# A change to a kernel

A Trainium2 kernel in raw Bass. Each change is traced through the code before it is run; then its result is given, and at the end why.

## The inputs

From the reference program:

~~~python
D_MODEL = 2048
BATCH = 1
SEQ = 256
DEPTH = 4
N_MIXERS = 3
ROPE_THETA = 10000.0
EPS = 1e-6
NEG = -1e30
DA_QK_DIM = 128
DA_V_DIM = 2 * DA_QK_DIM
DA_HEADS = D_MODEL // DA_V_DIM
DA_WIDTH = DA_HEADS * DA_V_DIM
DA_QBLOCK = 128
DA_IN = 2 * DA_HEADS * DA_QK_DIM * 2 + DA_WIDTH + DA_WIDTH
SW_HEAD_DIM = 64
SW_Q_HEADS = D_MODEL // SW_HEAD_DIM
SW_KV_HEADS = SW_Q_HEADS // 8
SW_GROUP = SW_Q_HEADS // SW_KV_HEADS
SW_WIDTH = SW_Q_HEADS * SW_HEAD_DIM
WINDOW = 128
SW_IN = SW_WIDTH + 2 * SW_KV_HEADS * SW_HEAD_DIM + SW_WIDTH
ML_HEADS = 8
ML_V_DIM = D_MODEL // ML_HEADS
ML_QK_DIM = ML_V_DIM // 2
ML_WIDTH = ML_HEADS * ML_V_DIM
ML_CHUNK = 64
ML_IN = 2 * ML_HEADS * ML_QK_DIM + ML_WIDTH + ML_WIDTH + 2 * ML_HEADS + ML_WIDTH
N_A = (DEPTH + 2) // 3
N_B = (DEPTH + 1) // 3
N_C = DEPTH // 3
kernel_name = "hybrid_diffattn_swa_sink_mlstm_gated"
_drawn_inputs = setup_inputs
def setup_inputs(seed: int = 0) -> dict:
    key = jax.random.key(seed)
    ks = jax.random.split(key, 16)
    f32 = jnp.float32
    nrm = lambda k, shape, s: jax.random.normal(k, shape, f32) * s
    x = jax.random.normal(ks[0], (BATCH, SEQ, D_MODEL), f32)
    positions = jnp.broadcast_to(jnp.arange(SEQ, dtype=jnp.int32), (BATCH, SEQ))
    norm_g = 1.0 + nrm(ks[1], (DEPTH, D_MODEL), 0.02)
    final_g = 1.0 + nrm(ks[2], (D_MODEL,), 0.02)
    da_w_in = nrm(ks[3], (N_A, D_MODEL, DA_IN), D_MODEL ** -0.5)
    da_w_out = nrm(ks[4], (N_A, DA_WIDTH, D_MODEL), DA_WIDTH ** -0.5)
    da_lambda = nrm(ks[5], (N_A, 4, DA_QK_DIM), 0.1)
    da_subln_g = 1.0 + nrm(ks[6], (N_A, DA_V_DIM), 0.02)
    sw_w_in = nrm(ks[7], (N_B, D_MODEL, SW_IN), D_MODEL ** -0.5)
    sw_w_out = nrm(ks[8], (N_B, SW_WIDTH, D_MODEL), SW_WIDTH ** -0.5)
    sw_sinks = nrm(ks[9], (N_B, SW_Q_HEADS), 0.5)
    ml_w_in = nrm(ks[10], (N_C, D_MODEL, ML_IN), D_MODEL ** -0.5)
    ib = nrm(ks[11], (N_C, ML_HEADS), 0.1)
    fb = 3.0 + nrm(ks[12], (N_C, ML_HEADS), 0.5)
    ml_b_gates = jnp.concatenate([ib, fb], axis=-1)
    ml_w_out = nrm(ks[13], (N_C, ML_WIDTH, D_MODEL), ML_WIDTH ** -0.5)
    ml_norm_g = 1.0 + nrm(ks[14], (N_C, ML_V_DIM), 0.02)
    return {"x": x, "positions": positions, "norm_g": norm_g, "final_g": final_g,
            "da_w_in": da_w_in, "da_w_out": da_w_out, "da_lambda": da_lambda, "da_subln_g": da_subln_g,
            "sw_w_in": sw_w_in, "sw_w_out": sw_w_out, "sw_sinks": sw_sinks,
            "ml_w_in": ml_w_in, "ml_b_gates": ml_b_gates, "ml_w_out": ml_w_out, "ml_norm_g": ml_norm_g}
def setup_inputs(seed=0):
    import zlib
    import numpy as np
    out = dict(_drawn_inputs(seed))
    spreads = {}
    factors = {'final_g': 2.766, 'da_subln_g': 4.482, 'sw_sinks': 5.723, 'ml_norm_g': 8.0}
    for name, (base, spread) in spreads.items():
        noise = np.random.default_rng([zlib.crc32(name.encode()), seed]).standard_normal(out[name].shape)
        drawn = base * np.exp(spread * noise) if base else spread * noise
        out[name] = __import__('jax').numpy.asarray(drawn.astype(out[name].dtype))
    for name, factor in factors.items():
        out[name] = (out[name] * factor).astype(out[name].dtype)
    return out
~~~

## The kernel

This version passes the check below. Parts that the changes do not touch are left out, as marked.

~~~python
import math
from contextlib import ExitStack
import numpy as np
import concourse.bass as bass
from concourse import mybir
P = 128
F32 = mybir.dt.float32
F32R = mybir.dt.float32r
I32 = mybir.dt.int32
ALU = mybir.AluOpType
ACT = mybir.ActivationFunctionType
AX_X = mybir.AxisListType.X
D = 2048
S = 256
T = S // P
KC = D // P
JW = 512
PAIRS = KC // 2
RING = 8
LAG = 4
# ... lines 21 to 25 left out
LAYERS = [("da", 0), ("sw", 0), ("ml", 0), ("da", 1)]
NL = len(LAYERS)
# ... lines 28 to 31 left out
BLK = 3 * P
# ... lines 33 to 35 left out
DA = dict(q_evac=11, q_T=10, q_copy=14, k_evac=19, k_T=18, k_copy=22, v_evac=27,
# ... lines 37 to 45 left out
COUNTS = {
    "tp_0":      ((0, 0, 4), (0, 4, 4), (0, 6, 4), (2, 3, 4)),
    "tp_1":      ((0, 0, 4), (0, 4, 4), (0, 6, 4), (3, 3, 4)),
    "sc_0":      ((0, 0, 0), (0, 3, 0), (0, 8, 0), (2, 2, 0)),
    "sc_1":      ((2, 0, 0), (0, 3, 0), (0, 5, 0), (2, 2, 0)),
    "t_hi":      ((0, 0, 16), (0, 4, 16), (0, 2, 16), (0, 4, 16)),
    "x_sq":      ((0, 0, 8), (0, 0, 8), (0, 0, 8), (0, 0, 8)),
    "roped":     ((0, 0, 0), (0, 4, 0), (2, 2, 0), (0, 0, 0)),
    "k_staged":  ((0, 0, 0), (0, 0, 0), (0, 1, 0), (0, 0, 0)),
    "v_staged":  ((0, 0, 0), (0, 0, 0), (0, 1, 0), (0, 0, 0)),
# ... lines 56 to 61 stand in the diff
    "g_scaled":  ((0, 0, 0), (0, 0, 0), (0, 2, 0), (0, 0, 0)),
    "ot_done":   ((0, 0, 0), (0, 0, 0), (0, 2, 0), (0, 0, 0)),
    "p_whole":   ((0, 0, 0), (0, 0, 0), (0, 0, 0), (0, 2, 0)),
    "p_lo":      ((0, 0, 0), (0, 0, 0), (0, 0, 0), (0, 2, 0)),
# ... lines 66 to 76 left out
def _bases():
    kinds = ["start"] + [k for k, _ in LAYERS]
    out = {}
    for name, by_kind in COUNTS.items():
        at, n = {}, 0
        for l, kind in enumerate(kinds):
# ... lines 83 to 92 left out
def in_iter(l, name, i, n):
    head, per, _ = _counts(l, name)
    return i * per + (BASE[name][l] + head + n)
# ... lines 96 to 100 left out
    for kind, _ in LAYERS:
# ... lines 102 to 111 left out
def emptied(l, j, i=0):
# ... lines 113 to 115 left out
    step = 2 * sum(w == who for w in EMPTIED_BY[LOOP0[l]:LOOP0[l] + per]) if in_loop else 0
    return who, i * step + 2 * sum(w == who for w in EMPTIED_BY[:j + 1])
class Own:
    def __init__(self, eng, sem):
        self.eng, self.sem, self.n, self.more = eng, sem, 0, 0
    def step(self, instruction):
        instruction.then_inc(self.sem, 1)
        self.n += 1
    def wait(self):
        self.eng.wait_ge(self.sem, self.more + self.n)
    def enter(self, i, per):
        self.at, self.per = self.n, per
        self.more = (i - 1) * per
    def leave(self):
        assert self.n - self.at == self.per, (self.n - self.at, self.per)
# ... lines 131 to 137 stand in the diff
    def __init__(self, l, phase, i, idx):
        self.l, self.kind, self.phase, self.i, self.idx = l, LAYERS[l][0], phase, i, idx
        self.period = PAIRS * ITER_JOBS[self.kind]
        self.first = isinstance(i, int)
        self.start = l == 0 and phase == "iter" and self.first
    def due(self, when):
        if self.phase == "iter" and when == self.idx:
            return self.i
        if self.phase == "iter" and when == self.idx + self.period and not self.first:
            return self.i - 1
        if self.phase == "out" and when == self.idx + self.period:
            return ITERS - 1
        return None
# ... lines 151 to 155 left out
def walk(eng, l, pair, own=None, who=None):
    kind = LAYERS[l][0]
# ... lines 158 to 174 left out
def build(nc, x, positions, norm_g, final_g, da_w_in, da_w_out, da_lambda, da_subln_g, sw_w_in, sw_w_out,
          sw_sinks, ml_w_in, ml_b_gates, ml_w_out, ml_norm_g, freqs, out):
    ctx = ExitStack()
    with ctx:
        def sb(name, shape, dt=F32):
            return ctx.enter_context(nc.sbuf_tensor(name, shape, dt))
        def sem(name):
            return ctx.enter_context(nc.semaphore(name))
# ... lines 183 to 187 left out
        qs, gs = (sb(n, [P, T, JW]) for n in ("qs", "gs"))
# ... lines 189 to 196 left out
        scr = sb("scr", [P, 8, BLK])
        scr_flat = scr[:].rearrange("p a b -> p (a b)")
# ... lines 199 to 204 left out
        mask_causal, mask_da, mask_sw = masks[:, P:2 * P], masks[:, 0:2 * P], masks[:, 2 * P:4 * P]
# ... lines 206 to 217 left out
        row_max, neg_max_t = sb("row_max", [P, 8, T]), sb("neg_max_t", [P, 8, T])
# ... lines 219 to 230 left out
        F_t = sb("F_t", [P, 3, 8])
        rcol = sb("rcol", [P, 3, 8])
        PAD = 64
        m_end = sb("m_end", [8, 1])
# ... lines 235 to 249 stand in the diff
                            for own, other in ((p_hi, v_hi), (p_lo, v_lo)))
        v_both = v_hi[:, 2 * BLK:2 * BLK + 2 * P].rearrange("p (t n) -> p t n", t=T)
        th_rows = th[:].rearrange("p t (c n) -> p (t c) n", c=2)
# ... lines 253 to 261 stand in the diff
        gate_rows = th[0:32, 0, 0:S]
        def bank(name):
            return ctx.enter_context(nc.psum_tensor(name, [P, 512], F32))
        acc = [[bank(f"acc{b}{t}") for t in range(T)] for b in range(2)]
        tp = [bank(f"tp{b}") for b in range(2)]
        sc = [bank(f"sc{b}") for b in range(2)]
        def ml_values(h, t):
            return (sc if t == 0 else tp)[h][:, 0:VW]
# ... lines 270 to 274 left out
        full = {n: sem(n + "_full") for n in ("tp_0", "tp_1", "sc_0", "sc_1")}
        free = {n: sem(n + "_free") for n in ("tp_0", "tp_1", "sc_0", "sc_1")}
        sig = {n: sem(n) for n in COUNTS if n not in full}
# ... lines 278 to 280 left out
        scores_seen = sem("scores_seen")
# ... lines 282 to 292 left out
        def scale_col(l, c2):
            kind, j = LAYERS[l]
            at = NL * KC + {"da": 2 * j, "ml": 4}.get(kind, 0) + c2
            return None if kind == "sw" else gcol[:, at:at + 1]
        @block.sync
        def _(sp):
            def load_x(n):
                cols = slice(JW * n, JW * n + JW)
                sp.dma_start(xres[:, :, cols], x[0, :, cols].rearrange("(t p) n -> p t n", p=P)).then_inc(x_in[n], 16)
# ... lines 302 to 314 left out
            def load_x0(c):
                cols = slice(S * c, S * c + S)
                sp.dma_start(xres[:, :, cols], x[0, :, cols].rearrange("(t p) n -> p t n", p=P)).then_inc(x0_in[c], 16)
# ... lines 318 to 385 left out
        def _(pool):
            own = Own(pool, pool_own)
            def select(ap, compare, fill, base, step, channel):
                pool.affine_select(out=ap, in_=ap, compare_op=compare, fill=fill, base=base,
                                   pattern=[[step, P]], channel_multiplier=channel).then_inc(consts, 1)
            own.step(pool.memset(ident[:], 0.0))
            own.wait()
# ... lines 393 to 401 left out
            own.wait()
# ... lines 403 to 407 left out
            def inverse_root(to, ms, ss, width):
                n = ms.shape[1]
                own.step(pool.tensor_tensor(ms, ss, inv_width[width][:, 0:n], ALU.mult))
                own.wait()
                own.step(pool.tensor_tensor(ms, ms, eps_t[:, 0:n], ALU.add))
                own.wait()
                return pool.tensor_tensor(to, ms, half_pow[:, 0:n], ALU.pow)
            for l in range(NL):
# ... lines 416 to 418 left out
                pool.tensor_scalar(rstd_half[:], rstd[:], 0.5, 0.0, ALU.mult, ALU.add).then_inc(rstd_ready, 1)
# ... lines 420 to 441 left out
        def _(act):
# ... lines 443 to 447 left out
            def start_up(idx):
# ... lines 449 to 459 left out
                if idx == 30:
                    act.wait_ge(wg_in, 16)
                    act.activation(wg_hi, wg_raw[:], ACT.Copy).then_inc(tables, 1)
# ... lines 463 to 485 left out
            def x_half_turned_hi(l, n, b):
                at = KC * (l + 1) + 4 * n + 2 * b
                cols = [gcol[:, at + c2:at + c2 + 1] for c2 in range(2)]
# ... lines 489 to 491 left out
            act.activation(junk_x[:, 0:1], ident[:, 0:1], ACT.Copy).then_inc(act_started, 1)
            act.wait_ge(free["sc_1"], 1)
# ... lines 494 to 497 left out
            def evac(l, J, i, b, dst, heads=None):
                act.wait_ge(pairs_done, PAIRS * (J + 1))
                act.wait_ge(rstd_ready, 2 * l + 2)
                for t in range(T):
# ... lines 502 to 504 left out
                    act.activation(dst[:, t], src, ACT.Copy, scale=rstd[:, t:t + 1]).then_inc(act_emptied, 1)
            def v_evac(l, J, i, b, dst, heads=None):
                act.wait_ge(pairs_done, PAIRS * (J + 1))
                act.wait_ge(rstd_ready, 2 * l + 2)
                for t in range(T):
# ... lines 510 to 512 left out
                    act.activation(dst[:, t], src, ACT.Copy, scale=rstd[:, t:t + 1]).then_inc(sig["v_hi"], 1)
# ... lines 514 to 518 left out
            def take(dst, name, b_ap, index):
                act.wait_ge(full[name], index + 1)
                act.activation(dst, b_ap, ACT.Copy).then_inc(free[name], 1)
            def exps(l, i, m, slot):
                scale = (128 if LAYERS[l][0] == "da" else 64) ** -0.5
                act.wait_ge(sig["neg_max"], in_iter(l, "neg_max", i, m + 1))
                for t in range(T):
                    cols = slice(0, P) if t == 0 else slice(P, BLK)
                    act.activation(scr[:, slot, cols], scr[:, slot, cols], ACT.Exp, bias=neg_max_t[:, slot, t:t + 1],
                                   scale=scale, accum_out=exp_sum[:, slot, t:t + 1]).then_inc(sig["exp_done"], 1)
            def squares(l, i, h, scale=None):
                ml = LAYERS[l][0] == "ml"
                act.wait_ge(full[f"sc_{h}"], in_iter(l, f"sc_{h}", i, 2 if ml else 3))
                if ml:
                    act.wait_ge(full[f"tp_{h}"], in_iter(l, f"tp_{h}", i, 2))
                for t in range(T):
# ... lines 535 to 537 left out
                    act.activation(junk_o[:], ml_values(h, t)[:, 0:S] if ml else sc[h][:, S * t:S * t + S], ACT.Square,
# ... lines 539 to 542 left out
                          index, [scale_col(l, 0), scale_col(l, 1)])
            def side_da(w, l):
                def job(i, j):
                    return LOOP0[l] + 4 * i + j
                par = LOOP0[l] % 2
# ... lines 548 to 558 stand in the diff
                    if (i := w.due(DA["softmax"] + m)) is not None:
                        exps(l, i, m, m)
                for h in range(2):
                    if (i := w.due(DA["p_copy"][h])) is not None:
                        act.wait_ge(full[f"tp_{h}"], in_iter(l, f"tp_{h}", i, 3))
                        act.activation(p_hi[:, h, :], tp[h][:, 0:BLK], ACT.Copy).then_inc(sig["p_hi"], 1)
                for h in range(2):
                    if (i := w.due(DA["ssq"][h])) is not None:
                        squares(l, i, h)
                if (i := w.due(DA["g_tanh"])) is not None:
                    tanh_half(l, job(i, 3), i, 1 - par, th)
                if (i := w.due(DA["o_split"])) is not None:
                    for b in range(2):
                        o_turned_hi(l, i, b, in_iter(l, f"tp_{b}", i, 3))
            def side_sw(w, l):
# ... lines 574 to 576 left out
                if (i := w.due(SW["v_stage"])) is not None:
                    wait_emptied(act, l, JOB0[l])
                    act.wait_ge(full["sc_1"], in_iter(l, "sc_1", i, 0))
                    act.activation(v_both[:, :, 0:64], ks[:, :, bass.ds(64 * i + S, 64)], ACT.Copy).then_inc(sig["v_hi"], 1)
                if (i := w.due(SW["q_evac"])) is not None:
# ... lines 582 to 588 stand in the diff
                        for a in range(2):
                            act.activation(q_part(True, b, a), q_turned(b, a), ACT.Copy).then_inc(sig["split_hi"], 1)
                for h in range(8):
                    if (i := w.due(SW["softmax"] + h)) is not None:
                        exps(l, i, h, h)
                    if (i := w.due(SW["p_copy"] + h)) is not None:
                        b, g = h % 2, h // 2
                        if b == 0:
                            act.wait_ge(full["sc_1"], in_iter(l, "sc_1", i, g))
                        act.wait_ge(full[f"tp_{b}"], in_iter(l, f"tp_{b}", i, 2 + g))
                        act.activation(sw_p_hi[g % 2][:, b, :], tp[b][:, 0:BLK], ACT.Copy).then_inc(sig["p_hi"], 1)
# ... lines 600 to 608 left out
            def side_sw_first(w, l):
                for g in range(4):
                    if (i := w.due(SW["o_sum"][g])) is not None:
                        act.wait_ge(full["sc_1"], in_iter(l, "sc_1", i, 2 + g))
                        if g or not isinstance(i, int) or i:
                            act.wait_ge(free["sc_1"], in_iter(l, "sc_1", i, 1 + g))
# ... lines 615 to 622 left out
            def side_ml(w, l):
# ... lines 624 to 626 left out
                if w.phase == "iter" and w.first:
# ... lines 628 to 639 left out
                    if w.idx == 17:
                        act.wait_ge(full["tp_1"], in_head(l, "tp_1", 3))
                        act.activation(exp_nm[:], tp[1][:, 0:16].rearrange("p (t h) -> p t h", t=T), ACT.Exp, scale=-1.0)\
                           .then_inc(free["tp_1"], 1)
# ... lines 644 to 651 left out
                for h in range(2):
                    if (i := w.due(ML["decay"][h])) is not None:
                        act.wait_ge(sig["decay_arg"], in_iter(l, "decay_arg", i, h + 1))
                        act.activation(scr[:, h, :], scr[:, h, :], ACT.Exp, scale=-1.0).then_inc(sig["exp_done"], 1)
                for h in range(2):
                    if (i := w.due(ML["weigh"][h])) is not None:
                        act.wait_ge(sig["p_whole"], in_iter(l, "p_whole", i, h + 1))
                        act.activation(p_hi[:, h, :], scr[:, 2 + h, :], ACT.Copy).then_inc(sig["p_hi"], 1)
# ... lines 660 to 676 left out
            def pair(w, j0, i, j, p):
# ... lines 678 to 693 left out
                act.activation(w_hi[:, q:q + 2, :], raw[:, q:q + 2, :], ACT.Copy).then_inc(hi_ready, 1)
# ... lines 695 to 701 left out
            for t in range(T):
                act.wait_ge(rstd_ready, 2 * NL + t + 1)
                for n in (1, 2):
                    part = xres[:, t, JW * n:JW * n + JW]
                    act.activation(part, part, ACT.Copy, scale=rstd[:, t:t + 1]).then_inc(y_act, 1)
# ... lines 707 to 709 left out
        def _(pe):
# ... lines 711 to 739 left out
            def three(out_ap, k_hi, k_lo, m_hi, m_lo, start, stop):
                pe.matmul(out_ap, k_hi, m_hi, start=start, stop=False)
                pe.matmul(out_ap, k_hi, m_lo, start=False, stop=False)
                return pe.matmul(out_ap, k_lo, m_hi, start=False, stop=stop)
# ... lines 744 to 748 left out
            def mixed(h, index):
# ... lines 750 to 752 left out
                _, last = weighted(sc[h][:, 0:S], sc[h][:, S:2 * S], h, va, vb)
                last.then_inc(full[name], 1)
            def side_da(w, l):
                if (i := w.due(DA["q_T"])) is not None:
                    pe.wait_ge(sig["roped"], in_iter(l, "roped", i, 2))
                    turn_eight(lambda t: qs[:, t, :], [in_iter(l, f"tp_{b}", i, 0) for b in range(2)])
                if (i := w.due(DA["k_T"])) is not None:
                    pe.wait_ge(sig["roped"], in_iter(l, "roped", i, 4))
                    turn_eight(lambda t: ks[:, t, :], [in_iter(l, f"tp_{b}", i, 1) for b in range(2)])
                for m in range(4):
                    if (i := w.due(DA["score"] + m)) is not None:
                        for b in range(2):
# ... lines 765 to 772 stand in the diff
                        fill_wait(f"tp_{h}", in_iter(l, f"tp_{h}", i, 2))
                        for c in range(3):
                            turn(tp[h][:, P * c:P * c + P], scr[:, 2 * h, P * c:P * c + P], f"tp_{h}" if c == 2 else None)
                    if (i := w.due(DA["pv"][h])) is not None:
                        pe.wait_ge(free[f"tp_{h}"], in_iter(l, f"tp_{h}", i, 3))
                        wait_emptied(pe, l, LOOP0[l] + 2, i)
                        mixed(h, in_iter(l, f"sc_{h}", i, 2))
                if (i := w.due(DA["o_T"])) is not None:
                    for b in range(2):
                        pe.wait_ge(free[f"sc_{b}"], in_iter(l, f"sc_{b}", i, 3))
                    turn_eight(lambda t: gs[:, t, :], [in_iter(l, f"tp_{b}", i, 3) for b in range(2)])
            def side_sw(w, l):
                if (i := w.due(SW["k_T"])) is not None:
                    pe.wait_ge(sig["k_staged"], in_iter(l, "k_staged", i, 1))
                    fill_wait("sc_1", in_iter(l, "sc_1", i, 0))
# ... lines 788 to 793 left out
                for g in range(4):
                    if (i := w.due(SW["pv"][g])) is not None:
# ... lines 796 to 798 left out
                        fill_wait("sc_1", in_iter(l, "sc_1", i, 1 + g))
                        oT = sc[1][:].rearrange("p (a n) -> p a n", a=2)
                        hi, lo = sw_p_hi[g % 2], sw_p_lo[g % 2]
                        pe.matmul(oT, v_both[:, 0, :], hi[:, :, 0:S], start=True, stop=False)
                        pe.matmul(oT, v_both[:, 0, :], lo[:, :, 0:S], start=False, stop=False)
                        pe.matmul(oT[:, :, P:S], v_both[:, 1, :], hi[:, :, S:BLK], start=False, stop=False)
                        pe.matmul(oT[:, :, P:S], v_both[:, 1, :], lo[:, :, S:BLK], start=False, stop=True)\
                          .then_inc(full["sc_1"], 1)
                for h in range(8):
                    if (i := w.due(SW["score"] + h)) is not None:
                        b = h // 4
                        if h == 0:
                            pe.wait_ge(free["sc_1"], in_iter(l, "sc_1", i, 1))
                        if h % 4 == 0:
                            pe.wait_ge(sig["split_lo"], in_iter(l, "split_lo", i, b + 1))
                        if h % 4 == 1:
# ... lines 815 to 824 stand in the diff
                        pe.wait_ge(sig["exp_done"], in_iter(l, "exp_done", i, 2 * h + 2))
                        fill_wait(f"tp_{b}", in_iter(l, f"tp_{b}", i, 1 + h // 2))
                        for c in range(3):
                            turn(tp[b][:, P * c:P * c + P], scr[:, h, P * c:P * c + P], f"tp_{b}" if c == 2 else None)
                for b in range(2):
                    if (i := w.due(SW["g_T"][b])) is not None:
                        pe.wait_ge(sig["g_scaled"], in_iter(l, "g_scaled", i, b + 1))
                        fill_wait(f"tp_{b}", in_iter(l, f"tp_{b}", i, 5))
                        for c in range(2):
                            for t in range(T):
                                turn(tp[b][:, S * c + P * t:S * c + P * t + P],
                                     gs[:, t, P * (2 * b + c):P * (2 * b + c) + P], f"tp_{b}" if c + t == 2 else None)
            def gates(w, l):
                if w.idx == 2:
# ... lines 839 to 843 left out
                    m.then_inc(full["tp_0"], 1)
                if w.idx == 4:
                    pe.wait_ge(free["tp_0"], in_head(l, "tp_0", 1))
                    for t in range(T):
                        m = pe.matmul(tp[1][:, 16 * t:16 * t + 16], gate_rows[:, P * t:P * t + P], fold[:], start=True, stop=True)
                    m.then_inc(full["tp_1"], 1)
                if w.idx == 7:
# ... lines 851 to 853 left out
                    pe.matmul(tp[1][:, 16:24], ones[:], lf[:, 0, :], start=True, stop=True).then_inc(full["tp_1"], 1)
# ... lines 855 to 916 left out
            def pair(w, j0, i, j, p):
# ... lines 918 to 920 left out
                slot = 2 * (p % LAG)
# ... lines 922 to 935 left out
                hi, lo = (ot_hi, ot_lo) if w.phase == "out" else (xt_hi, xt_lo)
                def chunk(k, t):
                    c = slice(P * t, P * t + P)
                    at = (slot + k - 2 * p) % RING
                    stop = k == KC - 1 or (j0 == J0_LAST and t == 1 and k == KC - RING - 1)
                    return three(acc[b][t][:], hi[:, k, c], lo[:, k, c], w_hi[:, at, :], w_lo[:, at, :], k == 0, stop)
                if J0_LAST == j0 and p >= PAIRS - LAG:
                    for k in (2 * p, 2 * p + 1):
                        m = chunk(k, 0)
                    if p == PAIRS - 1:
                        m.then_inc(tiles_done, 1)
                        wait_emptied(pe, NL - 1, J0_LAST - 1)
                        for n in range(2):
                            cols = slice(S * n, S * n + S)
                            for k in range(KC - RING, KC):
                                at = (slot + k - 2 * p) % RING
# ... lines 952 to 963 left out
                if w.start and w.idx == 5:
                    pe.wait_ge(gains_in, 48)
                    fill_wait("sc_1", 1)
                    pe.transpose(sc[1][:, 0:6], rows[64:70, :], ident[64:70, 64:70]).then_inc(full["sc_1"], 1)
# ... lines 968 to 976 left out
        def _(dve):
            own = Own(dve, dve_own)
            def chain(instruction):
                own.step(instruction)
                own.wait()
# ... lines 982 to 1007 left out
            dve.wait_ge(full["sc_1"], 1)
            dve.tensor_copy(gcol[:, 0:64], sc[1][:, 0:64]).then_inc(free["sc_1"], 1)
            dve.wait_ge(free["sc_1"], 1)
            def start_up(idx):
# ... lines 1012 to 1034 left out
                if idx == 15:
                    dve.wait_ge(full["sc_1"], 2)
                    dve.tensor_copy(gcol[:, 64:70], sc[1][:, 0:6]).then_inc(free["sc_1"], 1)
                    dve.wait_ge(free["sc_1"], 2)
                    for j, init in enumerate(inits):
                        cols = gcol[:, NL * KC + 2 * j:NL * KC + 2 * j + 2]
# ... lines 1041 to 1065 left out
            def x_half_turned_lo(l, n, b):
                at = KC * (l + 1) + 4 * n + 2 * b
# ... lines 1068 to 1074 left out
            def sum_squares(l):
                dve.wait_ge(sig["x_sq"], in_out(l, "x_sq", 8))
                dve.tensor_reduce(x_sum[:], x_ss[:], AX_X, ALU.add).then_inc(x_summed, 1)
            x_half_turned_lo(-1, 0, 0)
            def take(dst, name, b_ap, index):
                dve.wait_ge(full[name], index + 1)
                dve.tensor_copy(dst, b_ap).then_inc(free[name], 1)
            def rope(buf, t, heads, half, cos, sin, width, before):
# ... lines 1083 to 1088 left out
                own.step(dve.tensor_tensor(a, xv, c, ALU.mult))
                for side in range(2):
                    s = sin[:, t, side, :].unsqueeze(1).to_broadcast([P, heads, half])
                    own.step(dve.tensor_tensor(b[:, :, side, :], xv[:, :, 1 - side, :], s, ALU.mult))
                own.wait()
                dve.tensor_tensor(buf[:, t, 0:width], rope_a[:, 0:width], rope_b[:, 0:width], ALU.add)\
                   .then_inc(sig["roped"], 1)
            def row_maxima(l, i, m, slot, bank, index, mask):
                kind = LAYERS[l][0]
                name = f"sc_{bank}"
# ... lines 1099 to 1108 stand in the diff
                    op = dve.tensor_scalar(neg_max_t[:, slot, :], row_max[:, slot, :], -(128 ** -0.5), None, ALU.mult)
                else:
                    op = dve.tensor_scalar(neg_max_t[:, slot, :], row_max[:, slot, :], -(64 ** -0.5),
                                           sink_cur[:, slot:slot + 1], ALU.mult, ALU.min)
                op.then_inc(sig["neg_max"], 1)
            def gate(l, J, i, b, base_ap=None):
                dve.wait_ge(pairs_done, PAIRS * (J + 1))
                for t in range(T):
                    if base_ap is None:
                        dve.wait_ge(sig["tanh_done"], in_iter(l, "tanh_done", i, t + 1))
                        own.step(dve.tensor_scalar(th[:, t, :], th[:, t, :], 1.0, 0.5, ALU.add, ALU.mult))
                    else:
                        own.step(dve.tensor_scalar(base_ap[:, t, :], base_ap[:, t, :], 1.0, 0.25, ALU.add, ALU.mult))
                        own.wait()
                        dve.wait_ge(sig["tanh_done"], in_iter(l, "tanh_done", i, t + 1))
                        own.step(dve.scalar_tensor_tensor(th[:, t, :], th[:, t, :], 1.0, base_ap[:, t, :], ALU.add, ALU.mult))
                own.wait()
# ... lines 1126 to 1141 left out
            def v_rest(l, i, b, hi, lo, heads=None):
                for t in range(T):
# ... lines 1144 to 1147 left out
                    dve.scalar_tensor_tensor(lo[:, t], src, rstd[:, t:t + 1], hi[:, t].bitcast(F32), ALU.mult, ALU.subtract)\
                       .then_inc(dve_emptied, 1)
            def side_da(w, l):
                n_da = LAYERS[l][1]
                par = LOOP0[l] % 2
                for t in range(T):
                    if (i := w.due(DA["q_evac"] + t)) is not None:
                        wait_emptied(dve, l, LOOP0[l], i)
                        rope(qs, t, 4, 64, cos_a, sin_a, JW, in_iter(l, "roped", i, t))
# ... lines 1157 to 1166 stand in the diff
                for h in range(2):
                    if (i := w.due(DA["diff"][h])) is not None:
                        dve.wait_ge(sig["exp_done"], in_iter(l, "exp_done", i, 4 * h + 4))
                        chain(dve.reciprocal(exp_inv[:, 2 * h:2 * h + 2, :], exp_sum[:, 2 * h:2 * h + 2, :]))
                        chain(dve.tensor_scalar(exp_inv[:, 2 * h + 1, :], exp_inv[:, 2 * h + 1, :], lam[:, n_da:n_da + 1],
                                                None, ALU.mult))
                        blocks = (slice(0, P), slice(P, BLK))
                        for t, c in enumerate(blocks):
                            e1 = scr[:, 2 * h + 1, c]
                            own.step(dve.tensor_scalar(e1, e1, exp_inv[:, 2 * h + 1, t:t + 1], None, ALU.mult))
                        own.wait()
# ... lines 1178 to 1197 left out
            def side_sw(w, l):
                par = LOOP0[l] % 2
                for g in range(4):
                    if (i := w.due(SW["o_sum"][g])) is not None:
                        if g == 0:
                            wait_emptied(dve, l, LOOP0[l] + 1, i)
                        dve.wait_ge(full["sc_1"], in_iter(l, "sc_1", i, 2 + g))
                        dve.wait_ge(sig["o_rest"], in_iter(l, "o_rest", i, g + 1))
                        for a in range(2):
# ... lines 1207 to 1210 left out
                            else:
                                op.then_inc(free["sc_1"], 1)
# ... lines 1213 to 1219 left out
                if (i := w.due(SW["k_stage"])) is not None:
                    dve.wait_ge(sig["roped"], in_head(l, "roped", 2))
                    for a in range(2):
                        own.step(dve.tensor_copy(k_stage[:, :, a, :], ks[:, :, bass.ds(64 * i, 64)]))
                    dve.tensor_copy(sink_cur[:], sinks[:, bass.ds(8 * i, 8)]).then_inc(sig["k_staged"], 1)
                if (i := w.due(SW["v_stage"] + 1)) is not None:
                    dve.wait_ge(sig["v_hi"], in_iter(l, "v_hi", i, 1))
                    dve.tensor_tensor(v_both[:, :, 64:P], ks[:, :, bass.ds(64 * i + S, 64)], v_both[:, :, 0:64].bitcast(F32),
                                      ALU.subtract).then_inc(sig["v_staged"], 1)
# ... lines 1229 to 1235 stand in the diff
                        for a in range(2):
                            dve.wait_ge(sig["split_hi"], in_iter(l, "split_hi", i, 2 + 2 * b + a))
                            op = dve.tensor_tensor(q_part(False, b, a), q_turned(b, a), q_part(True, b, a).bitcast(F32),
                                                   ALU.subtract)
# ... lines 1240 to 1243 left out
                for g in range(2):
                    four = slice(4 * g, 4 * g + 4)
# ... lines 1246 to 1253 left out
                for g in range(2):
                    if (i := w.due(SW["g_scale"][g])) is not None:
                        four = slice(4 * g, 4 * g + 4)
                        wait_emptied(dve, l, LOOP0[l] + 1, i)
                        own.wait()
# ... lines 1259 to 1264 left out
                for b in range(2):
                    rows_b = th_rows[:, 2 * b:2 * b + 2, :]
                    if (i := w.due(SW["o_gate"][b])) is not None:
                        dve.wait_ge(full[f"tp_{b}"], in_iter(l, f"tp_{b}", i, 6))
                        dve.wait_ge(free["sc_1"], in_iter(l, "sc_1", i, 3 + 2 * b))
                        own.wait()
                        dve.tensor_tensor(th[:, b, :], tp[b][:], th[:, b, :], ALU.mult).then_inc(free[f"tp_{b}"], 1)
# ... lines 1272 to 1276 left out
                for h in range(8):
# ... lines 1278 to 1281 left out
                    if (i := w.due(SW["p_copy"] + 1 + h)) is not None:
# ... lines 1283 to 1285 left out
                        dve.tensor_tensor(sw_p_lo[g % 2][:, b, :], tp[b][:, 0:BLK], sw_p_hi[g % 2][:, b, :].bitcast(F32),
                                          ALU.subtract).then_inc(free[f"tp_{b}"], 1)
# ... lines 1288 to 1300 left out
            def gates(w, l):
# ... lines 1302 to 1304 left out
                if w.idx == 7:
                    dve.wait_ge(full["tp_0"], in_head(l, "tp_0", 1))
                    chain(dve.tensor_tensor(fold[:], ident[0:32, 0:16], ident[0:32, 16:32], ALU.add))
                    dve.tensor_copy(gate_rows, tp[0][0:32, 0:S]).then_inc(free["tp_0"], 1)
                if w.idx == 9:
                    dve.wait_ge(full["tp_1"], in_head(l, "tp_1", 1))
                    dve.wait_ge(rstd_ready, 2 * l + 2)
                    own.step(dve.scalar_tensor_tensor(gz[:, 0, :], tp[1][:, 0:16], rstd[:, 0:1], gbias[:], ALU.mult, ALU.add))
                    dve.scalar_tensor_tensor(gz[:, 1, :], tp[1][:, 16:32], rstd[:, 1:2], gbias[:], ALU.mult, ALU.add)\
                       .then_inc(free["tp_1"], 1)
                    own.wait()
                    dve.wait_ge(free["tp_1"], in_head(l, "tp_1", 1))
                    z = gz[:, :, 8:16]
                    dve.scalar_tensor_tensor(lf_a[:], z, -1.0, z, ALU.mult, ALU.min).then_inc(gate_dve, 1)
                if w.idx == 10:
                    dve.wait_ge(gate_act, 1)
                    dve.tensor_scalar(lf_u[:], lf_e[:], 1.0, None, ALU.add).then_inc(gate_dve, 1)
# ... lines 1322 to 1327 left out
                    dve.scalar_tensor_tensor(lf[:], gz[:, :, 8:16], 0.0, lf[:], ALU.min, ALU.add).then_inc(gate_dve, 1)
                if w.idx == 12:
                    dve.wait_ge(full["tp_1"], in_head(l, "tp_1", 2))
                    dve.tensor_copy(F_t[:].rearrange("p a b -> p (a b)"), tp[1][:, 0:24]).then_inc(free["tp_1"], 1)
                    dve.wait_ge(free["tp_1"], in_head(l, "tp_1", 2))
                    own.step(dve.tensor_tensor(rcol[:, 2, :], gz[:, 1, 0:8], F_t[:, 1, :], ALU.subtract))
                    chain(dve.tensor_tensor(rcol[:, 0, :], gz[:, 0, 0:8], F_t[:, 0, :], ALU.subtract))
                    dve.tensor_tensor(rcol[:, 1, :], rcol[:, 0, :], F_t[:, 2, :], ALU.add).then_inc(gate_dve, 1)
                if w.idx == 14:
                    dve.wait_ge(full["tp_0"], in_head(l, "tp_0", 2))
                    r = tp[0][0:8, :].rearrange("p (a t n) -> p a t n", a=2, t=T)
                    own.step(dve.tensor_copy(run_a[:, :, PAD:PAD + P], r[:, 0]))
                    dve.tensor_copy(F_r[:], r[:, 1]).then_inc(free["tp_0"], 1)
                    dve.wait_ge(free["tp_0"], in_head(l, "tp_0", 2))
                    own.wait()
                for n in range(7):
                    if w.idx == 14 + n // 4:
                        step = 2 ** n
# ... lines 1346 to 1348 left out
                if w.idx == 20:
                    dve.wait_ge(free["sc_1"], in_head(l, "sc_1", 2))
                    own.step(dve.memset(ml_v_hi[:, :, :, S:VW].bitcast(F32), 1.0))
                    dve.memset(ml_v_lo[:, :, :, S:VW].bitcast(F32), 0.0).then_inc(gate_dve, 1)
                if w.idx == 15:
# ... lines 1354 to 1358 left out
                    hi, lo = (m_split[at:at + 8].rearrange("p (t n) -> p t n", t=T) for at in (0, 32))
                    dve.tensor_tensor(m_r[:], top, F_r[:], ALU.add).then_inc(gate_dve, 1)
                    chain(dve.tensor_copy(hi, top))
                    dve.tensor_tensor(lo, top, hi.bitcast(F32), ALU.subtract).then_inc(gate_dve, 1)
            to_view = scr_flat[:, 4 * BLK:4 * BLK + T * JW].rearrange("p (t n) -> p t n", t=T)
            def side_ml(w, l):
# ... lines 1365 to 1369 left out
                for h in range(2):
# ... lines 1371 to 1388 left out
                    if (i := w.due(ML["weigh"][h])) is not None:
# ... lines 1390 to 1393 left out
                        own.wait()
                        dve.sem_inc(free[f"sc_{h}"])
                        dve.sem_inc(sig["p_whole"])
# ... lines 1397 to 1401 left out
                if (i := w.due(ML["den"])) is not None:
# ... lines 1403 to 1407 left out
                    own.wait()
# ... lines 1409 to 1419 left out
                if (i := w.due(ML["mix"])) is not None:
                    own.wait()
# ... lines 1422 to 1432 left out
            def add_residual(l, n):
                b = (OUT0[l] + n) % 2
                dve.wait_ge(pairs_done, PAIRS * OUT0[l] + X_END[n])
                for t in range(T):
                    part = xres[:, t, JW * n:JW * n + JW]
                    dve.tensor_tensor(part, part, acc[b][t][:], ALU.add).then_inc(dve_emptied, 1)
            def pair(w, j0, i, j, p):
# ... lines 1440 to 1451 left out
                dve.tensor_tensor(w_lo[:, q:q + 2, :], raw[:, q:q + 2, :], w_hi[:, q:q + 2, :].bitcast(F32),
                                  ALU.subtract).then_inc(lo_ready, 1)
# ... lines 1454 to 1463 left out
            def add_and_square(t, n):
                cols = slice(JW * last + S * n, JW * last + S * n + S)
# ... lines 1466 to 1472 left out
            for t in range(T):
# ... lines 1474 to 1476 left out
                own.wait()
# ... lines 1478 to 1507 left out
~~~

## The check

Each version is built for the chip and then run in the instruction-level simulator with its race detector on. The run must end, and the outputs must be finite and agree with the reference within bounds. A version can fail by a data race, a semaphore race, a deadlock, NaN or inf, wrong values, a read of memory that it has not written, or a refusal by the build. The simulator fills memory that was never written with NaN and refuses most reads of bytes that still belong to an earlier tile.

## Change 1, to the kernel above

~~~diff
--- before.py
+++ after.py
@@ -56,6 +56,7 @@
     "split_hi":  ((0, 0, 0), (0, 0, 0), (0, 5, 0), (0, 0, 0)),
     "split_lo":  ((0, 0, 0), (0, 0, 0), (0, 2, 0), (0, 0, 0)),
     "neg_max":   ((0, 0, 0), (0, 4, 0), (0, 8, 0), (0, 0, 0)),
+    "qk_hi":     ((0, 0, 0), (0, 4, 0), (0, 0, 0), (0, 0, 0)),
     "v_hi":      ((0, 0, 0), (0, 2, 0), (0, 1, 0), (0, 2, 0)),
     "p_hi":      ((0, 0, 0), (0, 2, 0), (0, 8, 0), (0, 2, 0)),
     "o_rest":    ((0, 0, 0), (0, 0, 0), (0, 4, 0), (0, 0, 0)),
@@ -131,7 +132,7 @@
         self.n += (ITERS - 2) * self.per
         self.more = 0
 OWN_STEPS = {
-    ("dve", "da"): 26, ("dve", "sw"): 26, ("dve", "ml"): 13,
+    ("dve", "da"): 26, ("dve", "sw"): 34, ("dve", "ml"): 13,
     ("pool", "da"): 4, ("pool", "sw"): 0, ("pool", "ml"): 2,
 }
 class Place:
@@ -235,15 +236,17 @@
         exp_nm = sb("exp_nm", [P, T, 8])
         VW = S + 2
         with ExitStack() as place:
-            qT, kT = (place.enter_context(nc.sbuf_tensor(n, [P, 4, S], F32)) for n in ("qT", "kT"))
-            v_all = place.enter_context(nc.sbuf_tensor("v_all", [P, T * 2 * VW], F32))
+            q0, k0 = (place.enter_context(nc.sbuf_tensor(n, [P, 4, P], F32)) for n in ("q0", "k0"))
+            q1_hi, q1_lo = (place.enter_context(nc.sbuf_tensor(n, [P, 4, P], F32R)) for n in ("q1_hi", "q1_lo"))
+            kT_hi, kT_lo = (place.enter_context(nc.sbuf_tensor(n, [P, 4, S], F32R)) for n in ("kT_hi", "kT_lo"))
         with ExitStack() as place:
             q_split = place.enter_context(nc.sbuf_tensor("q_split", [P, 8, S], F32R))
-            k_hi, k_lo = (place.enter_context(nc.sbuf_tensor(n, [P, S], F32R)) for n in ("k_hi", "k_lo"))
+            k_pair = place.enter_context(nc.sbuf_tensor("k_pair", [P, T, 2, P], F32R))
             o_rest = place.enter_context(nc.sbuf_tensor("o_rest", [64, 2, S], F32))
         picks, m_split = sb("picks", [P, 8, P], F32R), sb("m_split", [P, S], F32R)
         fold = sb("fold", [32, 16])
-        vs = v_all[:, 0:T * JW].rearrange("p (t n) -> p t n", t=T)
+        k_hi, k_lo = (k_pair[:, :, n, :] for n in range(2))
+        qT, kT = (a[:].rearrange("p (h t) n -> p h (t n)", t=T) for a in (q0, k0))
         da_v_hi, da_v_lo = (a[:, 0:T * JW].rearrange("p (t n) -> p t n", t=T) for a in (v_hi, v_lo))
         ml_v_hi, ml_v_lo = (a[:].rearrange("p (t h n) -> p t h n", t=T, h=2) for a in (v_hi, v_lo))
         sw_p_hi, sw_p_lo = ([own, other[:, 0:2 * BLK].rearrange("p (h n) -> p h n", h=2)]
@@ -253,9 +256,11 @@
         def q_part(hi, b, a):
             at = 64 * (a if hi else 1 - a)
             return q_split[at:at + 64].rearrange("p (b c a) n -> p b a c n", b=2, a=2)[:, b, a]
+        def turned(b):
+            return tp[b][:].rearrange("p (c n) -> p c n", c=2)
         def q_turned(b, a):
             return tp[b][64 * a:64 * a + 64, :].rearrange("p (c n) -> p c n", c=2)
-        vs_row, gs_row = (a[0:8].rearrange("p t n -> p (t n)") for a in (vs, gs))
+        vs_row, gs_row = scr_flat[0:8], gs[0:8].rearrange("p t n -> p (t n)")
         RUN = T * (PAD + P)
         run_a, run_b = (vs_row[:, RUN * n:RUN * n + RUN].rearrange("p (t n) -> p t n", t=T) for n in range(2))
         F_r, m_r = (gs_row[:, S * n:S * n + S].rearrange("p (t n) -> p t n", t=T) for n in range(2))
@@ -548,11 +553,15 @@
                 if (i := w.due(DA["q_evac"])) is not None:
                     evac(l, job(i, 0), i, par, qs)
                 if (i := w.due(DA["q_copy"])) is not None:
-                    take(qT[:, 0:2, :], "tp_0", tp[0][:], in_iter(l, "tp_0", i, 0))
+                    for b in range(2):
+                        act.wait_ge(full[f"tp_{b}"], in_iter(l, f"tp_{b}", i, 1))
+                        act.activation(q1_hi[:, 2 * b:2 * b + 2, :], turned(b)[:, :, P:S], ACT.Copy).then_inc(sig["qk_hi"], 1)
                 if (i := w.due(DA["k_evac"])) is not None:
                     evac(l, job(i, 1), i, 1 - par, ks)
                 if (i := w.due(DA["k_copy"])) is not None:
-                    take(kT[:, 0:2, :], "tp_0", tp[0][:], in_iter(l, "tp_0", i, 1))
+                    for b in range(2):
+                        act.wait_ge(full[f"tp_{b}"], in_iter(l, f"tp_{b}", i, 2))
+                        act.activation(kT_hi[:, 2 * b:2 * b + 2, :], turned(b), ACT.Copy).then_inc(sig["qk_hi"], 1)
                 if (i := w.due(DA["v_evac"])) is not None:
                     v_evac(l, job(i, 2), i, par, da_v_hi)
                 for m in range(4):
@@ -582,7 +591,8 @@
                     evac(l, LOOP0[l] + 2 * i, i, par, qs)
                 if (i := w.due(SW["k_copy"])) is not None:
                     act.wait_ge(full["sc_1"], in_iter(l, "sc_1", i, 1))
-                    act.activation(k_hi[:], sc[1][:, 0:S], ACT.Copy).then_inc(sig["split_hi"], 1)
+                    act.activation(k_hi, sc[1][:, 0:S].rearrange("p (t n) -> p t n", t=T), ACT.Copy)\
+                       .then_inc(sig["split_hi"], 1)
                 for b in range(2):
                     if (i := w.due(SW["q_hi"][b])) is not None:
                         act.wait_ge(full[f"tp_{b}"], in_iter(l, f"tp_{b}", i, 1))
@@ -765,8 +775,9 @@
                             pe.wait_ge(free[f"tp_{b}"], in_iter(l, f"tp_{b}", i, 2))
                         name, s = f"sc_{m % 2}", sc[m % 2]
                         fill_wait(name, in_iter(l, name, i, m // 2))
-                        pe.matmul(s[:, 0:P], qT[:, m, 0:P], kT[:, m, 0:P], start=True, stop=True)
-                        pe.matmul(s[:, P:BLK], qT[:, m, P:S], kT[:, m, :], start=True, stop=True).then_inc(full[name], 1)
+                        pe.matmul(s[:, 0:P], q0[:, m, :], k0[:, m, :], start=True, stop=True)
+                        three(s[:, P:BLK], q1_hi[:, m, :], q1_lo[:, m, :], kT_hi[:, m, :], kT_lo[:, m, :], True, True)\
+                            .then_inc(full[name], 1)
                 for h in range(2):
                     if (i := w.due(DA["p_T"][h])) is not None:
                         pe.wait_ge(sig["diff_done"], in_iter(l, "diff_done", i, 2 * h + 2))
@@ -815,10 +826,9 @@
                             pe.wait_ge(free[f"tp_{b}"], in_iter(l, f"tp_{b}", i, 1))
                         fill_wait("sc_0", in_iter(l, "sc_0", i, h))
                         q = q_split[:, h, :]
-                        pe.matmul(sc[0][:, 0:P], q[:, 0:P], k_hi[:, 0:P], start=True, stop=False)
-                        pe.matmul(sc[0][:, 0:P], q[:, 0:P], k_lo[:, 0:P], start=False, stop=True)
-                        pe.matmul(sc[0][:, P:BLK], q[:, P:S], k_hi[:], start=True, stop=False)
-                        pe.matmul(sc[0][:, P:BLK], q[:, P:S], k_lo[:], start=False, stop=True).then_inc(full["sc_0"], 1)
+                        pe.matmul(sc[0][:, 0:S], q[:, 0:P], k_pair[:, 0].rearrange("p a n -> p (a n)"), start=True, stop=True)
+                        pe.matmul(sc[0][:, S:2 * S], q[:, P:S], k_hi, start=True, stop=False)
+                        pe.matmul(sc[0][:, S:2 * S], q[:, P:S], k_lo, start=False, stop=True).then_inc(full["sc_0"], 1)
                 for h in range(8):
                     if (i := w.due(SW["p_T"] + h)) is not None:
                         b = h % 2
@@ -1099,10 +1109,19 @@
                 dve.wait_ge(full[name], index + 1)
                 dve.sem_inc(scores_seen)
                 s = sc[bank]
-                own.step(dve.tensor_tensor_reduce(scr[:, slot, 0:P], s[:, 0:P], mask_causal, 1.0, -3e38, ALU.add,
-                                                  ALU.max, row_max[:, slot, 0:1]))
-                dve.tensor_tensor_reduce(scr[:, slot, P:BLK], s[:, P:BLK], mask, 1.0, -3e38, ALU.add,
-                                         ALU.max, row_max[:, slot, 1:2]).then_inc(free[name], 1)
+                if kind == "sw":
+                    own.step(dve.tensor_tensor(scr[:, slot, 0:P], s[:, P:S], mask_causal, ALU.add))
+                    own.step(dve.tensor_tensor_reduce(scr[:, slot, P:BLK], s[:, S:2 * S], mask, 1.0, -3e38, ALU.add,
+                                                      ALU.max, row_max[:, slot, 1:2]))
+                    own.wait()
+                    dve.sem_inc(scores_seen)
+                    dve.tensor_tensor_reduce(scr[:, slot, 0:P], s[:, 0:P], scr[:, slot, 0:P], 1.0, -3e38, ALU.add,
+                                             ALU.max, row_max[:, slot, 0:1]).then_inc(free[name], 1)
+                else:
+                    own.step(dve.tensor_tensor_reduce(scr[:, slot, 0:P], s[:, 0:P], mask_causal, 1.0, -3e38, ALU.add,
+                                                      ALU.max, row_max[:, slot, 0:1]))
+                    dve.tensor_tensor_reduce(scr[:, slot, P:BLK], s[:, P:BLK], mask, 1.0, -3e38, ALU.add,
+                                             ALU.max, row_max[:, slot, 1:2]).then_inc(free[name], 1)
                 own.wait()
                 dve.wait_ge(free[name], index + 1)
                 if kind == "da":
@@ -1157,10 +1176,16 @@
                     if (i := w.due(DA["k_evac"] + t)) is not None:
                         wait_emptied(dve, l, LOOP0[l] + 1, i)
                         rope(ks, t, 4, 64, cos_a, sin_a, JW, in_iter(l, "roped", i, 2 + t))
-                if (i := w.due(DA["q_copy"])) is not None:
-                    take(qT[:, 2:4, :], "tp_1", tp[1][:], in_iter(l, "tp_1", i, 0))
-                if (i := w.due(DA["k_copy"])) is not None:
-                    take(kT[:, 2:4, :], "tp_1", tp[1][:], in_iter(l, "tp_1", i, 1))
+                for n, (at, whole, hi, lo, cols) in enumerate((("q_copy", q0, q1_hi, q1_lo, slice(P, S)),
+                                                               ("k_copy", k0, kT_hi, kT_lo, slice(0, S)))):
+                    if (i := w.due(DA[at])) is not None:
+                        for b in range(2):
+                            two = slice(2 * b, 2 * b + 2)
+                            dve.wait_ge(full[f"tp_{b}"], in_iter(l, f"tp_{b}", i, n + 1))
+                            dve.tensor_copy(whole[:, two, :], turned(b)[:, :, 0:P])
+                            dve.wait_ge(sig["qk_hi"], in_iter(l, "qk_hi", i, 2 * n + b + 1))
+                            dve.tensor_tensor(lo[:, two, :], turned(b)[:, :, cols], hi[:, two, :].bitcast(F32), ALU.subtract)\
+                               .then_inc(free[f"tp_{b}"], 1)
                 for m in range(4):
                     if (i := w.due(DA["softmax"] + m)) is not None:
                         row_maxima(l, i, m, m, m % 2, in_iter(l, f"sc_{m % 2}", i, m // 2), mask_da)
@@ -1229,7 +1254,8 @@
                 if (i := w.due(SW["k_copy"])) is not None:
                     dve.wait_ge(full["sc_1"], in_iter(l, "sc_1", i, 1))
                     dve.wait_ge(sig["split_hi"], in_iter(l, "split_hi", i, 1))
-                    dve.tensor_tensor(k_lo[:], sc[1][:, 0:S], k_hi[:].bitcast(F32), ALU.subtract).then_inc(free["sc_1"], 1)
+                    dve.tensor_tensor(k_lo, sc[1][:, 0:S].rearrange("p (t n) -> p t n", t=T), k_hi.bitcast(F32), ALU.subtract)\
+                       .then_inc(free["sc_1"], 1)
                 for b in range(2):
                     if (i := w.due(SW["q_lo"][b])) is not None:
                         dve.wait_ge(full[f"tp_{b}"], in_iter(l, f"tp_{b}", i, 1))
~~~

### Trace

1. Hunks in order.
- COUNTS: new semaphore `qk_hi`, 4 per da iteration.
- OWN_STEPS: dve/sw 26 to 34.
- SBUF: `qT`, `kT`, `v_all` replaced by `q0`, `k0` (F32), `q1_hi/lo`, `kT_hi/lo` (F32R); `k_hi/lo` become views of `k_pair` [P,T,2,P]; `qT`, `kT` become views of `q0`, `k0`; `vs` removed.
- `turned(b)`; `vs_row` moves to `scr_flat[0:8]`.
- ACT da: copies of `tp_0`, `tp_1` into `q1_hi`, `kT_hi`, incrementing `qk_hi`.
- ACT sw: `k_hi` copy with a 3-D pattern.
- PE da: block 0 from `q0`, `k0`; block 1 through `three`.
- PE sw: `sc[0][:, 0:S]` and `sc[0][:, S:2S]`.
- DVE `row_maxima`: new sw branch, second `scores_seen` increment.
- DVE da: `tensor_copy` into `q0`/`k0`, subtract into the lo parts, frees `tp_b`.
- DVE sw: `k_lo` with a 3-D pattern.

2. Counts. The sw branch has two `own.step` calls against one before; 8 heads give +8, and 26 + 8 = 34, so `Own.leave` holds. The da hunk adds no `own.step`, 26 stays. `qk_hi`: ACT increments 2 at q_copy and 2 at k_copy, total 4. DVE waits `2n+b+1` = 1, 2, 3, 4 above the base. `full[tp_b]`: old `take` waited index+1 = 1 and 2, the new waits are 1 and 2. `free[tp_b]`: DVE increments each bank once per n, twice per iteration, the amount the two takes gave per bank. The counts agree.

3. Space. The first place grows from 4096+4096+4128 = 12320 B to 4×2048 + 2×4096 = 16384 B per partition, +4064 B. The second stays at q_split 8192 + k_pair 2048 + o_rest 2048 = 12288 B. The total cannot be formed, most allocations being left out.

4. Operands. `k_hi = k_pair[:, :, 0, :]` is [P,2,128] with step 256 along the partition; the moving size is 256 columns. `k_pair[:, 0]` flattened is hi then lo of key tile 0, 256 columns. Outputs are 256 fp32, inside one bank. DVE subtracts have one PSUM input (`turned(b)`) and one SBUF input; `tensor_tensor(scr, s[:, P:S], mask_causal)` likewise. All are within the PSUM rules.

5. DA copies: can ACT and DVE touch one PSUM bank at once? Layer 0, i = 0, b = 0, base B of `tp_0`:
- ACT: `act.wait_ge(full["tp_0"], B+1)` then `act.activation(q1_hi[:, 0:2, :], turned(0)[:, :, P:S], ACT.Copy).then_inc(sig["qk_hi"], 1)`, reading columns 128..255 and 384..511 of `tp[0]`, all 128 partitions.
- DVE: `dve.wait_ge(full["tp_0"], B+1)` then `dve.tensor_copy(whole[:, two, :], turned(b)[:, :, 0:P])`, reading columns 0..127 and 256..383 of `tp[0]`, all 128 partitions.
- `dve.wait_ge(sig["qk_hi"], ...)` stands after that `tensor_copy`, and orders only the subtract.

Both engines start from the same increment at the same slot `DA["q_copy"]` = 14. ACT waits for nothing DVE increments in this block, and DVE's copy waits for nothing from ACT. The Trainium skill, page "PSUM — Partial Sum Buffer", states that any two engines on one bank and quadrant at once collide, a ScalarE read with a VectorE read included, even on disjoint columns. Before the change ACT took `tp_0` and DVE `tp_1`, so the banks were separate.

6. Do the pair loops close it? Lines around `pair` are left out. The printed parts have DVE's `w_lo` depend on ACT's `w_hi` (`hi_ready`). The same slot calls a side function and a pair step on each engine; whether the ACT side copy precedes a `hi_ready` increment that DVE awaits before its own side block is in unprinted lines. The printed sw code waits `split_hi` explicitly at the same slot, and the da hunk waits `qk_hi` explicitly for the subtract, so the printed lines order ACT before DVE only through those semaphores. For b = 1: DVE's copy of `tp[1]` follows the wait `qk_hi` ≥ 1, which covers only ACT's read of `tp[0]`; ACT's read of `tp[1]` is increment 2 and runs right then. At k_copy (slot 22), ACT reads all of `turned(b)` while DVE copies columns 0:P of each half: the same bytes. The pairs recur at i = 1 and through the last iteration, four per trip. On the printed lines this is an unordered two-engine access to `tp[0]` and `tp[1]`.

7. Release of `tp_b`. `free[tp_b]` fires on the subtract, which follows `qk_hi`, so ACT's read is finished. The earlier DVE copy has no increment; it precedes the subtract on a queue the PSUM page calls strict FIFO. PE's score waits `free[tp_b]` ≥ 2 for both b, reaching `q0`, `k0`, hi and lo. The copy's write of `k0` for b = 1 is covered by the next DVE instruction's completion, and is later than step 5 in any case.

8. DA scores. m = 0, bank `sc_0`: `q0·k0` with start at columns 0:128, complete; `three` then starts at 128:384, clearing the bank's bits but not data, and accumulates twice. Columns 0:128 are not accumulated again, so their values survive. The product is hi·hi + hi·lo + lo·hi over 256 keys, as intended.

9. SW scores. First matmul: columns 0:128 = q·k_hi tile 0, 128:256 = q·k_lo tile 0. Second group at 256:512 starts after it. DVE writes `scr[slot,0:P]` = lo part + `mask_causal`, then after `own.wait()` adds the hi part in place with max into `row_max[:, slot, 0:1]`. The second `own.wait()` and the `free` wait cover both maxima. The extra `scores_seen` increment doubles the sw count; no printed line waits on it, and its users, if any, are left out.

10. ML views. `qT = q0` as [P,2,256], enough for 2 heads; the ML lines using it are left out. `run_a`, `run_b` take 2×384 columns of `scr_flat`, slots 0 and 1, partitions 0..7. `run_a[:, :, PAD:PAD+P]` is written at idx 14; the writer of the pad columns is left out. Overlap with the sw layer's last reads of `scr` and ML's `decay` writes depends on unprinted lines. All this belongs to layer 2.

11. Weighing. No printed operand breaks a build rule; space is unsummed at +4064 B. The first fault met is in layer 0, iteration 0, slot 14: DVE's `tensor_copy` out of `tp[b]` is unordered against ACT's copy out of the same bank, since the `qk_hi` wait comes one line late. It precedes anything in sw or ml. The forecast is a PSUM bank conflict reported as a data race, with a pass possible only if unprinted pair waits order both reads.

Verdict before the run: it fails with a data race (chance of passing: 17 in 100).

### Result

The version failed with a data race.

~~~text
PsumBankConflict: PSUM bank conflict (core 0): Activation READ(tp0) and the earlier DVE READ(tp0) both use PSUM bank 4, partitions 0-31, and nothing orders them: the earlier instruction is DVE instruction #63 and engine Activation is only synchronized with DVE instructions through #62.
Prior Instruction I-10678 : DVE TensorCopy wait:S[tp_0_full]>=5 out=[dt.float32@q0_set:[[512, 128], [1, 256]]] in=[dt.float32@tp0_set:[[512, 128], [256, 2], [1, 128]]] 
Current Instruction I-1830 : ACT Activation wait:S[tp_0_full]>=5 out=[dt.float32r@q1_hi_set:[[512, 128], [1, 256]]] in=[dt.float32@tp0_set+128:[[512, 128], [256, 2], [1, 128]], 0, 1, 0] func=ActivationFunctionType.Copy  update:S[qk_hi]++1
~~~

## Trying a fix

Steps 5 and 6 found this: DVE #63 is the `tensor_copy` from `tp[0]` into `q0`; Activation's read into `q1_hi` is ordered only through #62. The repair must place the `qk_hi` wait before that copy, which also mends `tp_1` and `k_copy`.

~~~diff
--- before.py
+++ after.py
@@ -1183,6 +1183,6 @@
                             two = slice(2 * b, 2 * b + 2)
                             dve.wait_ge(full[f"tp_{b}"], in_iter(l, f"tp_{b}", i, n + 1))
+                            dve.wait_ge(sig["qk_hi"], in_iter(l, "qk_hi", i, 2 * n + b + 1))
                             dve.tensor_copy(whole[:, two, :], turned(b)[:, :, 0:P])
-                            dve.wait_ge(sig["qk_hi"], in_iter(l, "qk_hi", i, 2 * n + b + 1))
                             dve.tensor_tensor(lo[:, two, :], turned(b)[:, :, cols], hi[:, two, :].bitcast(F32), ALU.subtract)\
                                .then_inc(free[f"tp_{b}"], 1)
~~~

Each DVE read of `tp[b]` now follows the Activation read of that bank, and the bank is refilled only after the subtract's `free` increment. No count or allocation changes, and Activation waits for nothing DVE does in this block, so no cycle forms. What remains is what the first fault may have hidden: the ml views over `scr_flat` and `q0`, the doubled `scores_seen`, and the sw maxima. These rest partly on left-out lines, yet a pass is likely. Chance of passing: 82 in 100.

The patched version passed the check.

The run confirms that the moved `qk_hi` wait, with nothing else changed, clears the conflict in the simulator; the patched version was not run on a chip. It cures the fault and keeps the whole change. It gives up the overlap of DVE's copy with ACT's read of the same bank; the copy of `tp[0]` may still run beside ACT's read of `tp[1]`. The one moved line serves both banks and both slots.

## Why change 1 failed

The rule that decides the case is in the Trainium skill, "PSUM — Partial Sum Buffer": two engines may not use one bank and quadrant at once, read against read and disjoint columns included. Before the change ACT took `tp_0` and DVE `tp_1`, so different banks protected these reads. A chip could be harmed too (not run): by that page an overlap raises `PSUM_COLLISION` and readers mostly get wrong data.

The trace in hindsight. Step 5 decided it, with the bank, the shared wait on `full["tp_0"]` and the late `qk_hi` wait. Step 6 rested on left-out `pair` lines; the message settles that nothing there orders the two reads it names. The `tp[1]` and k_copy pairs of step 6 are not reported; the same moved wait covers them. Steps 3, 9 and 10 rested on left-out lines (space, `scores_seen`, `run_a` in `scr`). The patched version keeps those lines, and step 7's copy without its own increment, so none fails the check.

To carry over. When two engines access the same PSUM bank and 32-partition quadrant, as in an evacuation split between ScalarE and VectorE, check that every access by one engine is ordered before or after every access by the other, not only the access that needs the other's data. Disjoint columns do not make two reads safe.
